# A change to a kernel

A Trainium2 kernel in Tile. Each change is traced through the code before it is run; then its result is given, and at the end why.

## The inputs

From the reference program:

~~~python
D_MODEL = 1024
BATCH = 1
SEQ = 512
DEPTH = 2
CHUNK = 64
Q_BLOCK = 128
HEAD_DIM = 128
N_MIX_HEADS = D_MODEL // HEAD_DIM
MIX_WIDTH = N_MIX_HEADS * HEAD_DIM
A_HEADS = N_MIX_HEADS // 2
B_HEADS = N_MIX_HEADS - A_HEADS
C_HEADS = N_MIX_HEADS // 2
D_HEADS = N_MIX_HEADS - C_HEADS
A_HALF = HEAD_DIM // 2
A_W = A_HEADS * HEAD_DIM
B_W = B_HEADS * HEAD_DIM
C_W = C_HEADS * HEAD_DIM
D_W = D_HEADS * HEAD_DIM
CONV_W = 4
ROPE_THETA = 10000.0
RMS_EPS = 1e-6
PLE_DIM = 256
N_GROUPS = 4
EXPERTS_PER_GROUP = 4
N_EXPERTS = N_GROUPS * EXPERTS_PER_GROUP
TOP_K_IN_GROUP = 2
EXPERT_FF = D_MODEL // 2
EVEN_SPLITS = (A_W, A_W, A_W, B_W, B_W, B_W, B_W, B_HEADS, B_HEADS)
ODD_SPLITS = (C_W, C_W, C_W, C_W, C_HEADS, C_HEADS, D_W, D_W, D_W, D_HEADS)
EVEN_IN = sum(EVEN_SPLITS)
ODD_IN = sum(ODD_SPLITS)
kernel_name = 'hybrid_chunk_causal_trunk'
_first_inputs = setup_inputs
_narrow_inputs = setup_inputs
~~~

The reference program's inputs, by name, type and shape:

~~~text
x: float32 [1, 512, 1024]
p: float32 [2, 1, 512, 256]
norm_mix: float32 [2, 1024]
norm_ffn: float32 [2, 1024]
norm_final: float32 [1024]
ab_w_in: float32 [1, 1024, 3592]
ab_w_out: float32 [1, 1024, 1024]
a_lam_q1: float32 [1, 64]
a_lam_k1: float32 [1, 64]
a_lam_q2: float32 [1, 64]
a_lam_k2: float32 [1, 64]
a_subln: float32 [1, 128]
b_conv: float32 [1, 4, 1024]
b_igate_bias: float32 [1, 4]
b_fgate_bias: float32 [1, 4]
b_norm: float32 [1, 128]
cd_w_in: float32 [1, 1024, 3596]
cd_w_out: float32 [1, 1024, 1024]
c_conv: float32 [1, 4, 1536]
c_a_log: float32 [1, 4]
c_dt_bias: float32 [1, 4]
c_norm: float32 [1, 128]
d_fgate_bias: float32 [1, 4]
moe_w_group: float32 [2, 1024, 4]
moe_b_group: float32 [2, 4]
moe_w_router: float32 [2, 1024, 16]
moe_b_router: float32 [2, 16]
moe_w_gate: float32 [2, 16, 1024, 512]
moe_w_up: float32 [2, 16, 1024, 512]
moe_w_down: float32 [2, 16, 512, 1024]
ple_w_gate: float32 [2, 1024, 1024]
ple_w_proj: float32 [2, 256, 1024]
~~~

## The kernel

This version passes the check below. Parts that the changes do not touch are left out, as marked.

~~~python
import math
from contextlib import ExitStack
import concourse.bass as bass
import concourse.tile as tile
from concourse import mybir
from concourse._compat import with_exitstack
F32 = mybir.dt.float32
F32R = mybir.dt.float32r
BF = mybir.dt.bfloat16
I32 = mybir.dt.int32
AF = mybir.ActivationFunctionType
OP = mybir.AluOpType
AX = mybir.AxisListType
S = 512
DM = 1024
T = 4
KD = 8
NH = 4
HD = 128
NE = 16
FF = 512
EPS = 1e-6
NEG = -1e30
NX = 7
C_ID, C_IOTA, C_I16, C_E128, C_ONE, C_PIDX, C_GLOB = 0, 128, 256, 272, 288, 289, 296
C_MT, C_CH, C_LT, C_SEL, C_LOAD = 296, 424, 552, 680, 896
C_MN, C_COS, C_SIN, C_EVEN = 1192, 1704, 2216, 1536
C_BAND, C_MP, C_MS, C_ODD, C_END = 2728, 3624, 3752, 1152, 3880
P_SUB, P_BN, P_CN, P_CB, P_CC, P_GE, P_GO, P_RB, P_END = 0, 1, 2, 3, 35, 83, 86, 89, 91
RINGS = (0, 1, 2, 1, 0, 2, 1, 0, 2, 1)
RAW, SPLIT, LOW, MORE = 3, 4, 4, 3
AHEAD = (2, 2)
RB = {"v": 4, "w": 8, "c0": 10, "c1": 10}
PB = {"m": 4, "w": 4}
ODD_ORDER = ["C0", "C1", "V", "D0", "C2", "C3", ("C0", "C1"), "D1", ("D0", "C2"), "D2", "D3", ("C3", "D1", "D2", "D3")]
EVEN_OUT = [(0, 1, 2, 3), (4, 5, 6, 7)]
def _head(name):
    return int(name[1]) + (NH if name[0] == "D" else 0)
def _outs(heads):
    return [("out", nh, heads[i], heads[i + 1]) for nh in range(2) for i in range(0, len(heads), 2)]
def _layer_units(layer):
    if layer == 0:
        u = [("T", 2, k) for k in range(4)] + [("gates", 0)]
        for n in range(NH):
            u += [("F", 0, n), ("F", 1, n)]
        u += [("T", 5, k) for k in range(4)] + [("T", 6, k) for k in range(4)]
        for n in range(NH):
            u += [("F", 3, n), ("F", 4, n)]
        for heads in EVEN_OUT:
            u += _outs(heads)
    else:
        u = [("gates", 1)]
        for o in ODD_ORDER:
            if o == "V":
                u += [("T", 8, k) for k in range(4)]
            elif isinstance(o, tuple):
                u += _outs([_head(n) for n in o])
            else:
                u += [("F", i, int(o[1])) for i in ((0, 1, 2, 3) if o[0] == "C" else (6, 7))]
    if len(u) % 2:
        u += [("pad",)]
    u += [("router", layer), ("p", layer), ("pp", 0), ("pp", 1)]
    for e in range(NE + 1):
        u += [(m, e, k) if e < NE else ("pad",) for m in ("gate", "up") for k in range(4)]
        u += [("down", e - 1, k) if e else ("pad",) for k in range(4)]
    for nh in range(2):
        u += [("pg", nh, k) for k in range(4)]
    return u
UNITS = _layer_units(0) + _layer_units(1)
FIRST = [UNITS.index(("router", l)) // 2 + 2 for l in range(2)]
@with_exitstack
def tile_hybrid_trunk(ctx, tc, x, wst, gains, small, lam, cst, out, stop=None):
    nc = tc.nc
    def pool_(name, bufs, **k):
        return tc.tile_pool(name=name, bufs=bufs, reuse_waits="tile", **k)
    const = ctx.enter_context(pool_("const", 1))
    st = ctx.enter_context(pool_("st", 2))
    dram = ctx.enter_context(tc.tile_pool(name="dram", bufs=1, space=bass.MemoryType.DRAM))
    mm = nc.tensor.matmul
    act = nc.scalar.activation
    stt = nc.vector.scalar_tensor_tensor
    ts = nc.vector.tensor_scalar
    tt = nc.vector.tensor_tensor
    nc.scalar.preload_act_table_set("natural_log_exp_and_others")
    h = const.tile([128, T, DM], F32, name="h")
    sm = const.tile([128, P_END], F32, name="sm")
    cs = const.tile([128, C_GLOB], F32, name="cs")
    ident = cs[:, C_ID:C_ID + 128]
    iota = cs[:, C_IOTA:C_IOTA + 128]
    epsc = const.tile([128, 1], F32, name="epsc")
    nc.vector.memset(epsc, EPS)
    onesm = const.tile([128, 128], F32, name="onesm")
    nc.vector.memset(onesm, 1.0)
    onesb = const.tile([128, 128], BF, name="onesb")
    nc.vector.memset(onesb, 1.0)
    identb = const.tile([128, 128], BF, name="identb")
    maskc = const.tile([128, 128], BF, name="maskc")
    maskq = const.tile([128, 128], BF, name="maskq")
    ltri = const.tile([128, 128], BF, name="ltri")
    sel = const.tile([36, NH, 128], F32R, name="sel")
    class W:
        psum = None
        banks = {}
        ring = ""
        xtp = None
        pos = 0
        next = 0
        loaded = {}
        more = None
        rings = None
        turn = 0
    rawp = ctx.enter_context(pool_("rawp", RAW))
    wp = ctx.enter_context(pool_("wp", SPLIT))
    gp = ctx.enter_context(pool_("gp", 1))
    xt = [None, None]
    def room(cx):
        W.xtp = cx.enter_context(pool_("xt", 1))
    def transposed():
        xt[:] = [W.xtp.tile([128, KD, S], F32R, name="xt" + i) for i in "hl"]
    def banks(cx, **n):
        W.psum = cx.enter_context(pool_("psum", 1, space=bass.MemoryType.PSUM))
        W.banks = n
        W.ring = "w"
    def pm(shape):
        return W.psum.tile(shape, F32, name="m", bufs=W.banks["m"])
    def pw(shape):
        n = W.ring if W.ring in W.banks else "w"
        return W.psum.tile(shape, F32, name=n, bufs=W.banks[n])
    def gain_bc(i):
        g = gp.tile([128, DM], F32, name="gbc")
        nc.sync.dma_start(out=g, in_=gains[i:i + 1, :].to_broadcast([128, DM]))
        return g
    def load(src, eng=None, pool=None):
        ring = pool or rawp
        if W.rings and not pool:
            ring = W.rings[W.turn % len(W.rings)]
            W.turn += 1
        r = ring.tile([128, 2, 1024], F32, name="raw")
        (eng or nc.sync).dma_start(out=r, in_=src)
        return r
    def split(src, a=None):
        hi = wp.tile([128, 1024], F32R, name="whi")
        nc.scalar.copy(hi, src)
        lo = wp.tile([128, 1024], F32R, name="wlo")
        nc.vector.tensor_sub(lo, src, hi.bitcast(F32))
        if a:
            return (hi.rearrange("p (a b) -> p a b", a=a), lo.rearrange("p (a b) -> p a b", a=a))
        return hi, lo
    def ahead(eng=None, pool=None):
        c = W.next
        W.loaded[c] = load(wst[c], eng, pool)
        W.next += 1
    def load_x(t):
        nc.sync.dma_start(out=h[:, t, :], in_=x[t * 128:(t + 1) * 128, :])
    load_x(0)
    nc.sync.dma_start(out=cs, in_=cst[:, :C_GLOB])
    gain = gain_bc(0)
    ahead()
    for t in range(1, T):
        load_x(t)
    nc.sync.dma_start(out=sm, in_=small)
    nc.vector.tensor_copy(identb, ident)
    def unit(kind, a=None):
        while UNITS[W.pos][0] == "pad":
            W.pos += 1
        assert UNITS[W.pos][0] == kind, (UNITS[W.pos], kind)
        c, half = divmod(W.pos, 2)
        if c not in W.loaded:
            W.next = c
            ahead()
        W.pos += 1
        return split(W.loaded[c][:, half, :], a)
    def mm3(ps, l, r, start, stop):
        mm(ps, l[0], r[0], start=start, stop=False)
        mm(ps, l[0], r[1], start=False, stop=False)
        mm(ps, l[1], r[0], start=False, stop=stop)
    def norm_tile(pool, t, gbc, xn=None):
        ss = st.tile([128, 2], F32, name="nss", bufs=4)
        if xn is None:
            xn = pool.tile([128, DM], F32, name="xn")
        act(xn, h[:, t, :], AF.Square, accum_out=ss[:, 0:1])
        act(ss[:, 1:2], ss[:, 0:1], AF.Ln, bias=epsc, scale=1.0 / DM)
        act(ss[:, 0:1], ss[:, 1:2], AF.Exp, scale=-0.5)
        stt(xn, h[:, t, :], ss[:, 0:1], gbc, op0=OP.mult, op1=OP.mult)
        return xn
    def to_T(src, t):
        for half in range(2):
            ps = pw([128, 4, 128])
            for d in range(4):
                k = 4 * half + d
                nc.tensor.transpose(ps[:, d, :], src[:, k * 128:(k + 1) * 128], ident)
            o = (slice(None), slice(4 * half, 4 * half + 4), slice(t * 128, (t + 1) * 128))
            nc.scalar.copy(xt[0][o], ps)
            nc.vector.tensor_sub(xt[1][o], ps, xt[0][o].bitcast(F32))
    def proj_f(w, parts=1):
        ps = pm([128, S])
        for i in range(parts):
            c = slice(i * S // parts, (i + 1) * S // parts)
            for k in range(KD):
                mm3(ps[:, c], (w[0][:, k, :], w[1][:, k, :]), (xt[0][:, k, c], xt[1][:, k, c]), k == 0, k == KD - 1)
        return ps
    def proj_t(emit):
        ps = [pm([128, 512]) for _ in range(T)]
        for i in range(4):
            w = unit("T", 2)
            for t in range(T):
                c = slice(t * 128, (t + 1) * 128)
                for j in range(2):
                    k = 2 * i + j
                    mm3(ps[t], (xt[0][:, k, c], xt[1][:, k, c]), (w[0][:, j, :], w[1][:, j, :]), k == 0, k == 7)
        for t in range(T):
            emit(t, ps[t])
    def values(v):
        def emit(t, ps):
            for n in range(NH):
                nc.scalar.copy(v[n][:, t, :HD], ps[:, n * 128:(n + 1) * 128])
        proj_t(emit)
    def conv_silu(tmp, ps, wcol, o, scale=1.0):
        acc = tmp()
        act(acc, ps, AF.Copy, scale=sm[:, wcol + 3:wcol + 4])
        for j in range(1, 4):
            stt(acc[:, j:], ps[:, :S - j], sm[:, wcol + 3 - j:wcol + 4 - j], acc[:, j:], op0=OP.mult, op1=OP.add)
        e = tmp()
        nc.gpsimd.tensor_scalar(e, acc, -80.0, None, op0=OP.max)
        act(e, e, AF.Exp, scale=-1.0)
        act(e, e, AF.Ln, bias=1.0)
        act(e, e, AF.Exp, scale=-1.0)
        stt(o, acc, scale, e, op0=OP.mult, op1=OP.mult)
    def rows_split(r, rows):
        nc.vector.memset(r.bitcast(F32), 0.0)
        nc.scalar.copy(r[0:4, :], rows)
        nc.vector.tensor_sub(r[32:36, :], rows, r[0:4, :].bitcast(F32))
    def bcast(rows, n, which=None):
        ps = pw([128, S])
        mm(ps, (sel if which is None else which)[:, n, :], rows, start=True, stop=True)
        return ps
    def log_sigmoid_rows(r4, ps, r0, bias):
        f, a = r4(), r4()
        ts(f, ps[r0:r0 + 4, :], bias, None, op0=OP.add)
        ts(a, f, -1.0, None, op0=OP.mult)
        tt(a, a, f, op=OP.max)
        act(a, a, AF.Exp, scale=-1.0)
        act(a, a, AF.Ln, bias=1.0)
        stt(f, f, 0.0, a, op0=OP.min, op1=OP.subtract)
        return f, a
    def cols_of(c, rows):
        ps = pw([128, T, NH])
        for t in range(T):
            nc.tensor.transpose(ps[:, t, :], rows[:, t * 128:(t + 1) * 128], ident[:4, :4])
        nc.vector.tensor_copy(c, ps)
    def mean_ln(tmp, src, scale):
        sq = tmp()
        act(sq, src, AF.Square)
        ps = pw([128, S])
        mm(ps, onesm, sq, start=True, stop=True)
        l = tmp()
        act(l, ps, AF.Ln, bias=epsc, scale=scale)
        return l
    def out_proj(mix):
        m = len(mix)
        for nh in range(2):
            w = [unit("out", 2) for _ in range(m // 2)]
            for t in range(T):
                c = slice(t * 128, (t + 1) * 128)
                ps = pm([128, 512])
                for j in range(m):
                    x_, w_ = mix[j], w[j // 2]
                    mm3(ps, (x_[0][:, c], x_[1][:, c]), (w_[0][:, j % 2, :], w_[1][:, j % 2, :]), j == 0, j == m - 1)
                r = slice(nh * 512, (nh + 1) * 512)
                tt(h[:, t, r], h[:, t, r], ps, op=OP.add)
    def softmax_block(p, ps, n):
        nm = st.tile([128, 4], F32, name="nm", bufs=6)
        nc.vector.reduce_max(nm[:, 0:1], ps[:, :n], axis=AX.X)
        ts(nm[:, 1:2], nm[:, 0:1], -1.0, None, op0=OP.mult)
        act(p[:, :n], ps[:, :n], AF.Exp, bias=nm[:, 1:2], accum_out=nm[:, 2:3])
        nc.vector.reciprocal(nm[:, 3:4], nm[:, 2:3])
        return p, nm[:, 3:4]
    def put_T(wt, p, i):
        ps = pw([128, 4, 128])
        for j in range(i + 1):
            nc.tensor.transpose(ps[:, j, :], p[:, j * 128:(j + 1) * 128], ident)
        nc.scalar.copy(wt[:, :i + 1, i * 128:(i + 1) * 128], ps[:, :i + 1, :])
    def put_Tj(wt, p, i):
        ps = pw([128, 4, 128])
        for j in range(i + 1):
            nc.tensor.transpose(ps[:, j, :], p[:, j * 128:(j + 1) * 128], ident)
        for j in range(i + 1):
            nc.scalar.copy(wt[j][:, i * 128:(i + 1) * 128], ps[:, j, :])
    def pv(v, wt):
        o = pw([128, S])
        for j in range(T):
            w = wt[j] if isinstance(wt, list) else wt[:, j]
            mm(o[:, j * 128:], v[:, j, :HD], w[:, j * 128:], start=(j == 0), stop=(j == T - 1))
        return o
    yrow = dram.tile([NE * 128 + 1, DM], F32, name="yrow")
    xrow = dram.tile([S, DM], F32, name="xrow")
    def norm_T(g, more=None):
        with pool_("np", 4) as np_:
            xns = [norm_tile(np_, t, g) for t in range(T)]
            transposed()
            for t, xn in enumerate(xns):
                to_T(xn, t)
            if more:
                more(np_)
    def masks(pool):
        c2 = pool.tile([128, C_LOAD], F32, name="c2", bufs=1)
        nc.gpsimd.dma_start(out=c2, in_=cst[:, C_MT:C_MT + C_LOAD])
        nc.vector.tensor_copy(maskq, c2[:, 0:128])
        nc.vector.tensor_copy(maskc, c2[:, 128:256])
        nc.vector.tensor_copy(ltri, c2[:, 256:384])
        nc.vector.tensor_copy(sel, c2[:36, 384:896].rearrange("p (h c) -> p h c", h=NH))
    def finish(pool, src, bufs=7):
        hi = pool.tile([128, S], F32R, name="mixh", bufs=bufs)
        lo = pool.tile([128, S], F32R, name="mixl", bufs=bufs)
        nc.scalar.copy(hi, src)
        nc.vector.tensor_sub(lo, src, hi.bitcast(F32))
        return hi, lo
    def even_mixer():
        with ExitStack() as cx:
            room(cx)
            banks(cx, m=5, w=3)
            norm_T(gain, masks)
            mp = cx.enter_context(pool_("mp", 2))
            xp = cx.enter_context(pool_("xp", 2))
            tmp = lambda: mp.tile([128, S], F32, name="tmp", bufs=8)
            ce = mp.tile([128, C_EVEN], F32, name="ce", bufs=1)
            nc.gpsimd.dma_start(out=ce, in_=cst[:, C_MN:C_MN + C_EVEN])
            mn, cosb, sinb = ce[:, 0:S], ce[:, S:2 * S], ce[:, 2 * S:3 * S]
            cosb = cosb[:, None, :].to_broadcast([128, 2, S])
            sinb = sinb[:, None, :].to_broadcast([128, 2, S])
            acol = mp.tile([128, T, NH], F32, name="acol", bufs=1)
            ecol = mp.tile([128, T, NH], F32, name="ecol", bufs=1)
            mrs = mp.tile([36, S], F32R, name="mrs", bufs=1)
            lmb = st.tile([128, 4], F32, name="lmb", bufs=1)
            sgain = st.tile([128, 1], F32, name="sgain", bufs=1)
            nlam = lmb[:, 2:3]
            lm = mp.tile([128, 4, 64], F32, name="lm", bufs=1)
            nc.gpsimd.dma_start(out=lm, in_=lam[None].to_broadcast([128, 4, 64]))
            lmt = mp.tile([128, 2, 64], F32, name="lmt", bufs=1)
            tt(lmt, lm[:, 0:4:2, :], lm[:, 1:4:2, :], op=OP.mult)
            nc.vector.reduce_sum(lmb[:, 0:2], lmt, axis=AX.X)
            act(lmb[:, 0:2], lmb[:, 0:2], AF.Exp)
            lam_init = 0.8 - 0.6 * math.exp(-0.3 * 0)
            stt(lmb[:, 2:3], lmb[:, 0:1], -1.0, lmb[:, 1:2], op0=OP.mult, op1=OP.add)
            ts(lmb[:, 2:3], lmb[:, 2:3], -lam_init, None, op0=OP.add)
            ts(sgain, sm[:, P_SUB:P_SUB + 1], 1.0 - lam_init, None, op0=OP.mult)
            va = [mp.tile([128, T, HD + 1], F32, name="v", bufs=6) for _ in range(NH)]
            values(va)
            gps = proj_f(unit("gates", 8))
            r4 = lambda: tmp()[0:4, :]
            lf, ar = log_sigmoid_rows(r4, gps, 32, sm[32:36, P_GE:P_GE + 1])
            fc = r4()
            one4 = cs[0:4, C_ONE:C_ONE + 1].to_broadcast([4, S])
            nc.vector.tensor_tensor_scan(fc, one4, lf, 0.0, op0=OP.mult, op1=OP.add)
            stt(ar, gps[0:4, :], sm[0:4, P_GE:P_GE + 1], fc, op0=OP.add, op1=OP.subtract)
            mr = r4()
            nc.vector.tensor_tensor_scan(mr, one4, ar, 0.0, op0=OP.mult, op1=OP.max)
            cols_of(acol, ar)
            em = lf
            tt(em, fc, mr, op=OP.add)
            ts(em, em, -85.0, None, op0=OP.max)
            act(em, em, AF.Exp, scale=-1.0)
            rows_split(mrs, mr)
            cols_of(ecol, em)
            mix = []
            for n in range(NH):
                qk = mp.tile([128, 2, S], F32, name="qk")
                for i in range(2):
                    ps = proj_f(unit("F", 8))
                    act(qk[:, i, :], ps, AF.Copy, scale=0.125 if i == 0 else 1.0)
                sw = mp.tile([128, 2, S], F32, name="sw", bufs=1)
                for q in range(4):
                    nc.gpsimd.dma_start(out=sw[q * 32:(q + 1) * 32], in_=qk[(q ^ 1) * 32:(q ^ 1) * 32 + 32])
                nc.gpsimd.tensor_tensor(sw, sw, sinb, op=OP.mult)
                tt(qk, qk, cosb, op=OP.mult)
                tt(qk, qk, sw, op=OP.add)
                wt = mp.tile([128, 4, S], F32, name="wt", bufs=1)
                for i in range(T):
                    nk = 128 * (i + 1)
                    pr = []
                    for m in range(2):
                        ps = pw([128, S])
                        r = slice(64 * m, 64 * m + 64)
                        mm(ps[:, :nk], qk[r, 0, i * 128:(i + 1) * 128], qk[r, 1, :nk], start=True, stop=False)
                        mm(ps[:, nk - 128:nk], identb, maskc, start=False, stop=True)
                        pr.append(softmax_block(tmp(), ps, nk))
                    c1 = st.tile([128, 1], F32, name="c1", bufs=4)
                    tt(c1, pr[1][1], nlam, op=OP.mult)
                    ts(pr[1][0][:, :nk], pr[1][0][:, :nk], c1, None, op0=OP.mult)
                    stt(pr[0][0][:, :nk], pr[0][0][:, :nk], pr[0][1], pr[1][0][:, :nk], op0=OP.mult, op1=OP.add)
                    put_T(wt, pr[0][0], i)
                o = pv(va[n], wt)
                l = mean_ln(tmp, o, 1.0 / HD)
                act(l, l, AF.Exp, scale=-0.5)
                stt(l, o, sgain, l, op0=OP.mult, op1=OP.mult)
                mix.append(finish(xp, l))
            vb = [mp.tile([128, T, HD + 1], F32, name="v", bufs=6) for _ in range(NH)]
            for n in range(NH):
                nc.gpsimd.memset(vb[n][:, :, HD:], 1.0)
            values(vb)
            og = mp.tile([128, T, 512], F32, name="og", bufs=1)
            proj_t(lambda t, ps: ts(og[:, t, :], ps, -80.0, None, op0=OP.max))
            act(og, og, AF.Exp, scale=-1.0)
            act(og, og, AF.Ln, bias=1.0)
            act(og, og, AF.Exp, scale=-1.0)
            mixb = []
            for n in range(NH):
                qk = mp.tile([128, 2, S], F32, name="qk")
                q, k = qk[:, 0, :], qk[:, 1, :]
                conv_silu(tmp, proj_f(unit("F", 8)), P_CB + 4 * n, q)
                conv_silu(tmp, proj_f(unit("F", 8)), P_CB + 4 * (NH + n), k, HD ** -0.5)
                if n == NH - 1:
                    out_proj(mix)
                mb = bcast(mrs, n)
                at = mp.tile([128, 4, S], F32, name="wt", bufs=1)
                for j in range(T):
                    c = slice(j * 128, S)
                    stt(at[:, j, c], mb[:, c], acol[:, j, n:n + 1], mn[:, :S - j * 128], op0=OP.subtract, op1=OP.max)
                    act(at[:, j, c], at[:, j, c], AF.Exp, scale=-1.0)
                    ps = pw([128, S])
                    mm(ps[:, c], k[:, j * 128:(j + 1) * 128], q[:, c], start=True, stop=True)
                    tt(at[:, j, c], at[:, j, c], ps[:, c], op=OP.mult)
                nd = [pw([128, 2, HD + 1]) for _ in range(2)]
                for t in range(T):
                    for j in range(t + 1):
                        mm(nd[t // 2][:, t % 2, :], at[:, j, t * 128:(t + 1) * 128], vb[n][:, j, :],
                           start=(j == 0), stop=(j == t))
                dn = st.tile([128, 2, T], F32, name="dn")
                for i in range(2):
                    act(dn[:, 0, 2 * i:2 * i + 2], nd[i][:, :, HD], AF.Abs)
                tt(dn[:, 0, :], dn[:, 0, :], ecol[:, :, n], op=OP.max)
                nc.vector.reciprocal(dn[:, 0, :], dn[:, 0, :])
                o = tmp()
                o3 = o.rearrange("p (t d) -> p t d", t=T)
                sq = tmp()
                for t in range(T):
                    c = slice(t * 128, (t + 1) * 128)
                    ts(o[:, c], nd[t // 2][:, t % 2, :HD], dn[:, 0, t:t + 1], None, op0=OP.mult)
                    act(sq[:, c], o[:, c], AF.Square, accum_out=dn[:, 1, t:t + 1])
                act(dn[:, 1, :], dn[:, 1, :], AF.Ln, bias=epsc, scale=1.0 / HD)
                act(dn[:, 1, :], dn[:, 1, :], AF.Exp, scale=-0.5)
                for t in range(T):
                    stt(o3[:, t, :], o3[:, t, :], dn[:, 1, t:t + 1], og[:, t, n * 128:(n + 1) * 128],
                        op0=OP.mult, op1=OP.mult)
                ps = pw([128, T, 128])
                for t in range(T):
                    nc.tensor.transpose(ps[:, t, :], o3[:, t, :], ident)
                ps = ps.rearrange("p t d -> p (t d)")
                hi = xp.tile([128, S], F32R, name="mixh", bufs=7)
                lo = xp.tile([128, S], F32R, name="mixl", bufs=7)
                bn = sm[:, P_BN:P_BN + 1]
                act(hi, ps, AF.Copy, scale=bn)
                stt(lo, ps, bn, hi.bitcast(F32), op0=OP.mult, op1=OP.subtract)
                mixb.append((hi, lo))
            out_proj(mixb)
    def odd_mixer():
        with ExitStack() as cx:
            room(cx)
            banks(cx, **PB)
            norm_T(gain_bc(2))
            mp = cx.enter_context(pool_("mp", 2))
            xp = cx.enter_context(pool_("xp", 2))
            tmp = lambda: mp.tile([128, S], F32, name=W.ring, bufs=RB[W.ring])
            co = mp.tile([128, C_ODD], F32, name="co", bufs=1)
            nc.gpsimd.dma_start(out=co, in_=cst[:, C_BAND:C_BAND + C_ODD])
            band = lambda i: co[:, 128 * i:128 * i + 128][:, None, :].to_broadcast([128, T, 128])
            mpos = co[:, C_MP - C_BAND:C_MP - C_BAND + 128]
            mstr = co[:, C_MS - C_BAND:C_MS - C_BAND + 128]
            idb = ident[:, None, :].to_broadcast([128, T, 128])
            q3 = lambda a: a.rearrange("p (c i) -> p c i", c=T)
            blk = lambda a, c: a[:, c * 128:(c + 1) * 128]
            bcol = mp.tile([128, T, NH], F32, name="bcol", bufs=1)
            betc = mp.tile([128, T, NH], F32, name="betc", bufs=1)
            ktc = mp.tile([128, T, NH], F32, name="ktc", bufs=1)
            brs = mp.tile([36, S], F32R, name="brs", bufs=1)
            crs = mp.tile([36, S], F32R, name="crs", bufs=1)
            gps = proj_f(unit("gates", 8), 2)
            r4 = lambda: tmp()[0:4, :]
            one4 = cs[0:4, C_ONE:C_ONE + 1].to_broadcast([4, S])
            ea = st.tile([4, 1], F32, name="ea", bufs=1)
            act(ea, sm[0:4, P_GO + 1:P_GO + 2], AF.Exp)
            sp, sa = r4(), r4()
            ts(sp, gps[0:4, :], sm[0:4, P_GO:P_GO + 1], None, op0=OP.add)
            ts(sa, sp, -1.0, None, op0=OP.mult)
            tt(sa, sa, sp, op=OP.max)
            act(sa, sa, AF.Exp, scale=-1.0)
            act(sa, sa, AF.Ln, bias=1.0)
            stt(sp, sp, 0.0, sa, op0=OP.max, op1=OP.add)
            ts(sp, sp, ea, -1.0, op0=OP.mult, op1=OP.mult)
            for c in range(T):
                nc.vector.tensor_tensor_scan(blk(sa, c), blk(one4, c), blk(sp, c), 0.0, op0=OP.mult, op1=OP.add)
            cols_of(bcol, sa)
            rows_split(brs, sa)
            be = r4()
            ts(be, gps[32:36, :], -80.0, None, op0=OP.max)
            act(be, be, AF.Exp, scale=-1.0)
            act(be, be, AF.Ln, bias=1.0)
            act(be, be, AF.Exp, scale=-1.0)
            cols_of(betc, be)
            act(ktc, bcol, AF.Exp)
            tt(ktc, ktc, betc, op=OP.mult)
            lf, fc = log_sigmoid_rows(r4, gps, 64, sm[64:68, P_GO:P_GO + 1])
            nc.vector.tensor_tensor_scan(fc, one4, lf, 0.0, op0=OP.mult, op1=OP.subtract)
            rows_split(crs, fc)
            mix = {}
            def mixer_c(o_, n):
                q, k, v = tmp(), tmp(), tmp()
                pt = 1 if n else 2
                conv_silu(tmp, proj_f(unit("F", 8), pt), P_CC + 4 * n, q)
                conv_silu(tmp, proj_f(unit("F", 8), pt), P_CC + 4 * (NH + n), k)
                conv_silu(tmp, proj_f(unit("F", 8), pt), P_CC + 4 * (2 * NH + n), v)
                gc = tmp()
                nc.scalar.copy(gc, proj_f(unit("F", 8)))
                for src, sc in ((q, HD ** -0.5), (k, 1.0)):
                    l = mean_ln(tmp, src, 1.0)
                    act(l, l, AF.Exp, scale=-0.5)
                    stt(src, src, sc, l, op0=OP.mult, op1=OP.mult)
                bb = bcast(brs, n)
                dc = st.tile([128, 2, T], F32, name="dc")
                nc.vector.tensor_copy(dc[:, 0, :], bb[:, 127::128])
                tt(dc[:, 1, :], dc[:, 0, :], bcol[:, :, n], op=OP.subtract)
                act(dc, dc, AF.Exp)
                gn, gt, qd = tmp(), tmp(), tmp()
                for c in range(T):
                    stt(blk(gn, c), blk(bb, c), bcol[:, c, n:n + 1], mstr, op0=OP.subtract, op1=OP.max)
                    stt(blk(gt, c), blk(bb, c), bcol[:, c, n:n + 1], mpos, op0=OP.subtract, op1=OP.min)
                act(qd, bb, AF.Exp)
                act(gn, gn, AF.Exp, scale=-1.0)
                act(gt, gt, AF.Exp)
                tt(qd, qd, q, op=OP.mult)
                col = lambda a: a[:, :, None].to_broadcast([128, T, 128])
                ps = pw([128, T, 128])
                for c in range(T):
                    nc.tensor.transpose(ps[:, c, :], blk(k, c), ident)
                kt = tmp()
                nc.scalar.copy(q3(kt), ps)
                ps = pw([128, T, 128])
                for c in range(T):
                    nc.tensor.transpose(ps[:, c, :], blk(v, c), ident)
                vt = tmp()
                nc.scalar.copy(q3(vt), ps)
                ps = pw([128, T, 128])
                for c in range(T):
                    mm(ps[:, c, :], blk(k, c), blk(k, c), start=True, stop=True)
                for c in range(T):
                    stt(blk(gn, c), ps[:, c, :], betc[:, c, n:n + 1], blk(gn, c), op0=OP.mult, op1=OP.mult)
                ps = pw([128, T, 128])
                for c in range(T):
                    mm(ps[:, c, :], blk(k, c), blk(q, c), start=True, stop=True)
                tt(q3(gt), q3(gt), ps, op=OP.mult)
                ps = pw([128, T, 128])
                for c in range(T):
                    nc.tensor.transpose(ps[:, c, :], blk(gn, c), ident)
                at, ti, tv, xs = tmp(), tmp(), tmp(), tmp()
                nc.scalar.copy(q3(at), ps)
                tt(q3(ti), q3(gn), band(0), op=OP.mult)
                tt(q3(ti), q3(ti), idb, op=OP.add)
                ps = pw([128, T, 128])
                for c in range(T):
                    nc.tensor.transpose(ps[:, c, :], blk(ti, c), ident)
                nc.scalar.copy(q3(tv), ps)
                for i in range(1, 7):
                    ps = pw([128, T, 128])
                    for c in range(T):
                        mm(ps[:, c, :], blk(at, c), blk(ti, c), start=True, stop=True)
                    tt(q3(xs), ps, band(i), op=OP.mult)
                    if i < 6:
                        ps = pw([128, T, 128])
                        for c in range(T):
                            mm(ps[:, c, :], blk(tv, c), blk(xs, c), start=True, stop=True)
                        tt(q3(ti), q3(ti), ps, op=OP.add)
                    ps = pw([128, T, 128])
                    for c in range(T):
                        mm(ps[:, c, :], blk(xs, c), blk(tv, c), start=True, stop=True)
                    tt(q3(tv), q3(tv), ps, op=OP.add)
                u, w, tb = tmp(), tmp(), tmp()
                tt(q3(tb), q3(tv), col(betc[:, :, n]), op=OP.mult)
                ps = pw([128, T, 128])
                for c in range(T):
                    mm(ps[:, c, :], blk(tb, c), blk(vt, c), start=True, stop=True)
                nc.scalar.copy(q3(u), ps)
                tt(q3(tv), q3(tv), col(ktc[:, :, n]), op=OP.mult)
                ps = pw([128, T, 128])
                for c in range(T):
                    mm(ps[:, c, :], blk(kt, c), blk(tv, c), start=True, stop=True)
                nc.scalar.copy(q3(w), ps)
                kd = tmp()
                tt(q3(kd), q3(kt), col(dc[:, 1, :]), op=OP.mult)
                o = pw([128, T, 128])
                sn = None
                for c in range(T):
                    if c:
                        ps = pw([128, 128])
                        mm(ps, blk(w, c), sn, start=True, stop=True)
                        tt(blk(u, c), blk(u, c), ps, op=OP.subtract)
                        mm(o[:, c, :], sn, blk(qd, c), start=True, stop=False)
                    mm(o[:, c, :], blk(u, c), blk(gt, c), start=(c == 0), stop=True)
                    if c < T - 1:
                        ps = pw([128, 128])
                        mm(ps, blk(kd, c), blk(u, c), start=True, stop=True)
                        s2 = mp.tile([128, 128], F32, name="state")
                        if c:
                            stt(s2, sn, dc[:, 0, c:c + 1], ps, op0=OP.mult, op1=OP.add)
                        else:
                            nc.vector.tensor_copy(s2, ps)
                        sn = s2
                oo = o.rearrange("p c i -> p (c i)")
                l = mean_ln(tmp, oo, 1.0 / HD)
                e = tmp()
                nc.gpsimd.tensor_scalar(e, gc, -80.0, None, op0=OP.max)
                act(e, e, AF.Exp, scale=-1.0)
                act(e, e, AF.Ln, bias=1.0)
                stt(e, l, 0.5, e, op0=OP.mult, op1=OP.add)
                act(e, e, AF.Exp, scale=-1.0)
                stt(e, oo, sm[:, P_CN:P_CN + 1], e, op0=OP.mult, op1=OP.mult)
                tt(e, e, gc, op=OP.mult)
                mix[o_] = finish(xp, e, 5)
            def mixer_d(o_, n, vd):
                q, k = tmp(), tmp()
                act(q, proj_f(unit("F", 8)), AF.Copy, scale=HD ** -0.5)
# ... lines 621 to 634 left out
            for o in ODD_ORDER:
                W.ring = {"V": "v", "C0": "c0", "C1": "c1", "C2": "c0", "C3": "c1"}.get(o, "w")
                if o == "V":
                    vd = [q3(tmp()) for _ in range(NH)]
# ... lines 639 to 645 left out
    zero = const.tile([128, DM // 128], F32, name="zero")
    nc.vector.memset(zero, 0.0)
    nc.gpsimd.dma_start(out=yrow[NE * 128:, :].rearrange("o (p d) -> (o p) d", p=128), in_=zero)
    def moe(cx, low, layer):
        lowp = low.enter_context(pool_("low", LOW))
        kp_ = cx.enter_context(pool_("kp", 1, side="right"))
        W.more = cx.enter_context(pool_("more", MORE, side="right"))
        cw = kp_.tile([128, 2, T], F32, name="cw")
        rowi = kp_.tile([128, 2, T], I32, name="rowi")
        exi = kp_.tile([1, 8], I32, name="exi")
        exf = kp_.tile([1, 8], F32, name="exf")
        toki = kp_.tile([128, NE], I32, name="toki")
        tokx = kp_.tile([128, NX], F32, name="tokx")
        tokn = kp_.tile([128, 1], I32, name="tokn")
        cnt = kp_.tile([128, 1], F32, name="cnt")
        xloc = kp_.tile([128, 2, T], F32, name="xloc")
        pj = kp_.tile([128, T, DM], F32, name="pj")
        banks(cx, m=4, w=4)
        def gather(idx):
            xg = kp_.tile([128, DM], F32, name="xg", bufs=2)
            nc.gpsimd.indirect_dma_start(out=xg, out_offset=None, in_=xrow,
                                         in_offset=bass.IndirectOffsetOnAxis(ap=idx, axis=0))
            return xg
        with ExitStack() as rx:
            rp = rx.enter_context(pool_("ro", 1))
            room(rx)
            wr = unit("router", 8)
# ... lines 673 to 675 left out
            for t, xn in enumerate(xns):
                to_T(xn, t)
                nc.gpsimd.dma_start(out=xrow[t * 128:(t + 1) * 128, :], in_=xn)
            ps = pm([128, S])
            for half in range(2):
# ... lines 681 to 683 left out
            rl = rp.tile([20, S], F32, name="rl")
# ... lines 685 to 688 left out
            lg = rp.tile([128, T, 20], F32, name="lg")
# ... lines 690 to 692 left out
            def first_max(v, w, ii, name, one=None):
                m = rp.tile([128, T], F32, name=name + "m")
                nc.vector.reduce_max(m, v, axis=AX.X)
                b = lambda a: a[:, :, None].to_broadcast([128, T, w])
                o = rp.tile([128, T, w], F32, name=name + "o")
                tt(o, v, b(m), op=OP.is_equal)
                tt(o, o, ii, op=OP.mult)
                f = rp.tile([128, T], F32, name=name + "f")
# ... lines 701 to 707 left out
            pen = rp.tile([128, T, 4], F32, name="pen")
            ts(pen, go, -NEG, NEG, op0=OP.mult, op1=OP.add)
            ev = rp.tile([128, T, NE], F32, name="ev")
            tt(ev.rearrange("p t (g e) -> p t g e", g=4), lg[:, :, 4:20].rearrange("p t (g e) -> p t g e", g=4),
               pen[:, :, :, None].to_broadcast([128, T, 4, 4]), op=OP.add)
            o12 = rp.tile([128, 2, T, NE], F32, name="o12")
            m1, o1 = first_max(ev, NE, i16, "a", o12[:, 0])
            ev2 = rp.tile([128, T, NE], F32, name="ev2")
            stt(ev2, o1, 3 * NEG, ev, op0=OP.mult, op1=OP.add)
            m2, o2 = first_max(ev2, NE, i16, "b", o12[:, 1])
            ob = rp.tile([128, T, NE], BF, name="ob")
# ... lines 719 to 726 left out
            wb = rp.tile([128, 2, 2, T, NE], BF, name="wb")
            wx = rp.tile([128, 2, 2, T, NX], BF, name="wx")
# ... lines 729 to 733 left out
            om = rp.tile([128, 2, T, NE], F32, name="om", bufs=3)
            pos = rp.tile([128, 2, T], F32, name="pos")
            tt(om, o12, bj(pp[:, :T, :]), op=OP.mult)
            nc.vector.reduce_sum(pos, om, axis=AX.X)
            def tokens(at, w, n):
                wh = rp.tile([128, 2, T, 128], BF, name="wh")
                tp = pw([128, n])
                for t in range(T):
                    for j in range(2):
                        ts(wh[:, j, t, :], iota, at[:, j, t:t + 1], None, op0=OP.is_equal)
                        for m in range(2):
                            mm(tp, wh[:, j, t, :], w[:, j, m, t, :], start=(t + j + m == 0), stop=(t == T - 1 and j + m == 2))
                return tp
            nc.vector.tensor_copy(toki, tokens(pos, wb, NE))
            xg = [gather(toki[:, e:e + 1]) for e in range(2)]
            tot = rp.tile([128, NE], F32, name="tot")
            nc.vector.tensor_copy(tot, pp[:, T, :])
            ext = rp.tile([128, 2, NE], F32, name="ext")
# ... lines 752 to 756 left out
            xe = rp.tile([1, 8, NE], F32, name="xe")
# ... lines 758 to 763 left out
            rb = rp.tile([128, NE], F32, name="rb")
            tt(rb, ext[:, 1, :], ext[:, 0, :], op=OP.subtract)
            ts(rb, rb, 128.0, -128.0, op0=OP.mult, op1=OP.add)
            sums = rp.tile([128, 2, 2, T], F32, name="sums")
            for i, a in enumerate((e128, rb)):
                om = rp.tile([128, 2, T, NE], F32, name="om", bufs=3)
                tt(om, o12, a[:, None, None, :].to_broadcast([128, 2, T, NE]), op=OP.mult)
                nc.vector.reduce_sum(sums[:, i], om, axis=AX.X)
            over = rp.tile([128, 2, T], F32, name="over")
            rowf = rp.tile([128, 2, T], F32, name="rowf")
# ... lines 774 to 781 left out
            eqx = rp.tile([128, 2, T, NX], F32, name="eqx")
# ... lines 783 to 785 left out
            ge = rp.tile([128, 2, T, NX], F32, name="ge")
# ... lines 787 to 789 left out
            slot = rp.tile([128, 2, T], F32, name="slot")
# ... lines 791 to 799 left out
            pt = rp.tile([128, T, 4], F32, name="pt")
            tt(pt, lg[:, :, 0:4], b4(gm), op=OP.subtract)
            act(pt, pt, AF.Exp)
            ptop = rp.tile([128, T], F32, name="ptop")
            nc.vector.reduce_sum(ptop, pt, axis=AX.X)
            nc.vector.reciprocal(ptop, ptop)
            ee = rp.tile([128, T], F32, name="ee")
            tt(ee, m2, m1, op=OP.subtract)
            act(ee, ee, AF.Exp)
            er = rp.tile([128, T], F32, name="er")
# ... lines 810 to 822 left out
        with pool_("wk", 2) as wk:
            def turned(xg, emit):
                for half in range(2):
                    ps = pw([128, 4, 128])
                    for d in range(4):
                        k = 4 * half + d
                        nc.tensor.transpose(ps[:, d, :], xg[:, k * 128:(k + 1) * 128], ident)
                    emit(slice(4 * half, 4 * half + 4), ps)
            def split_x(e, xg):
                eh = wk.tile([128, KD, 128], F32R, name="eh")
                el = wk.tile([128, KD, 128], F32R, name="el")
                def emit(k, ps):
                    nc.scalar.copy(eh[:, k, :], ps)
                    nc.vector.tensor_sub(el[:, k, :], ps, eh[:, k, :].bitcast(F32))
                turned(xg, emit)
                return eh, el
            def swiglu(g, u):
                s = wk.tile([128, FF], F32, name="sg")
                ts(s, g, -80.0, None, op0=OP.max)
                act(s, s, AF.Exp, scale=-1.0)
                act(s, s, AF.Ln, bias=1.0)
                act(s, s, AF.Exp, scale=-1.0)
                tt(s, s, g, op=OP.mult)
                tt(s, s, u, op=OP.mult)
                ps = pw([128, 4, 128])
                for f in range(4):
                    nc.tensor.transpose(ps[:, f, :], s[:, f * 128:(f + 1) * 128], ident)
                return ps
            def split_h(ps):
                hh = wk.tile([128, 4, 128], F32R, name="hh")
                hl = wk.tile([128, 4, 128], F32R, name="hl")
                nc.scalar.copy(hh, ps)
                nc.vector.tensor_sub(hl, ps, hh.bitcast(F32))
                return hh, hl
# ... lines 857 to 860 left out
            for e in range(NE + 1):
# ... lines 862 to 877 left out
                if e:
# ... lines 879 to 884 left out
                    y = wk.tile([128, DM], F32, name="y")
# ... lines 886 to 888 left out
            for _ in range(2):
                ahead(pool=W.more)
            with tc.issue_after(put.ins):
                nx = nc.values_load(exi[0:1, NX:NX + 1], min_val=0, max_val=NX,
                                    skip_runtime_bounds_check_because="1024 places fill at most 7 further blocks")
            with tc.For_i(0, nx, 1) as xi:
                ex = nc.sync.value_load(exi[0:1, bass.ds(xi, 1)], min_val=0, max_val=NE - 1)
                xgx = gather(tokn)
                eq = wk.tile([128, NX], F32, name="eq", bufs=1)
                ef = wk.tile([128, 1], F32, name="ef", bufs=1)
# ... lines 899 to 904 left out
                def part(c, i, a=None):
                    if c not in raw:
                        raw[c] = load(src(c), pool=rawp)
                    return split(raw[c][:, i, :], a)
# ... lines 909 to 925 left out
                y = wk.tile([128, DM], F32, name="y")
                for nh in range(2):
                    nc.scalar.copy(y[:, nh * 512:(nh + 1) * 512], yp[nh])
                sc = wk.tile([128, 2, 2, 128], F32, name="sc", bufs=1)
                scT = wk.tile([128, T, 128], F32, name="scT", bufs=1)
# ... lines 931 to 946 left out
    def ple(cx, layer, cw, rowi, pj):
        room(cx)
        mp = cx.enter_context(pool_("pl", 1))
        for t in range(T):
            for j in range(2):
                yg = mp.tile([128, DM], F32, name="yg", bufs=8)
                last = nc.gpsimd.indirect_dma_start(
                    out=yg, out_offset=None, in_=yrow,
                    in_offset=bass.IndirectOffsetOnAxis(ap=rowi[:, j, t:t + 1], axis=0))
# ... lines 956 to 958 left out
            to_T(h[:, t, :], t)
        with tc.issue_after(last.ins):
            for _ in range(AHEAD[layer]):
                ahead(nc.gpsimd)
        for nh in range(2):
            w = [unit("pg", 2) for _ in range(4)]
            for t in range(T):
# ... lines 966 to 970 left out
                s = mp.tile([128, 512], F32, name="sg", bufs=3)
# ... lines 972 to 978 left out
    def finish_h():
        for t in range(T):
            nc.sync.dma_start(out=out[t * 128:(t + 1) * 128, :], in_=h[:, t, :])
    for layer in range(2):
        (odd_mixer if layer else even_mixer)()
        if stop == f"mix{layer}":
            return finish_h()
        with ExitStack() as cx:
            with ExitStack() as low:
                r = moe(cx, low, layer)
            ple(cx, layer, *r)
        if stop == f"ple{layer}":
            return finish_h()
    with pool_("np", 2) as np_:
        g = gain_bc(4)
        for t in range(T):
            nc.sync.dma_start(out=out[t * 128:(t + 1) * 128, :], in_=norm_tile(np_, t, g))
def _constants():
    import numpy as np
    c = np.zeros((128, C_END), np.float32)
    p = np.arange(128)[:, None]
# ... lines 1000 to 1025 left out
def _pack(i):
    import numpy as np
    f = {k: np.asarray(v) for k, v in i.items()}
    widths = {0: (512,) * 7 + (4, 4), 1: (512,) * 4 + (4, 4) + (512,) * 3 + (4,)}
# ... lines 1030 to 1090 left out
_NAMES = ["x", "wst", "gains", "small", "lam", "cst"]
def kernel(**inputs):
    import numpy as _np
    import concourse.bacc as _bacc
    import concourse.tile as _tile
    from concourse import mybir as _mybir
    from concourse.bass_utils import run_bass_kernel_spmd as _run
    packed = _pack(inputs)
    nc = _bacc.Bacc("TRN2", target_bir_lowering=False, num_devices=1)
    arrays, args = {}, []
    for name in _NAMES:
        a = _np.ascontiguousarray(packed[name])
        arrays[f"in_{name}_dram"] = a
        args.append(nc.dram_tensor(f"in_{name}_dram", a.shape, _mybir.dt.from_np(a.dtype), kind="ExternalInput").ap())
    args.append(nc.dram_tensor("out_0_dram", (S, DM), F32, kind="ExternalOutput").ap())
    with _tile.TileContext(nc) as tc:
        tile_hybrid_trunk(tc, *args)
    r = _run(nc, [arrays], core_ids=[0])
    return r.results[0]["out_0_dram"].reshape(1, S, DM)
~~~

## The check

Each version is built for the chip and then run in the instruction-level simulator with its race detector on. The run must end, and the outputs must be finite and agree with the reference within bounds. A version can fail by a data race, a semaphore race, a deadlock, NaN or inf, wrong values, a read of memory that it has not written, or a refusal by the build. The simulator fills memory that was never written with NaN and refuses most reads of bytes that still belong to an earlier tile. Tile gives a tile its slot at its first write; tiles of one tag take their slots in the order in which the code first writes them, while other ready work may be reordered; a deadlock over slots is found when the kernel is built.

## Change 1, to the kernel above

~~~diff
--- before.py
+++ after.py
@@ -30,7 +30,7 @@
 RINGS = (0, 1, 2, 1, 0, 2, 1, 0, 2, 1)
 RAW, SPLIT, LOW, MORE = 3, 4, 4, 3
 AHEAD = (2, 2)
-RB = {"v": 4, "w": 8, "c0": 10, "c1": 10}
+RB = {"v": 4, "w": 6, "c0": 7, "c1": 7}
 PB = {"m": 4, "w": 4}
 ODD_ORDER = ["C0", "C1", "V", "D0", "C2", "C3", ("C0", "C1"), "D1", ("D0", "C2"), "D2", "D3", ("C3", "D1", "D2", "D3")]
 EVEN_OUT = [(0, 1, 2, 3), (4, 5, 6, 7)]
@@ -457,6 +457,8 @@
         with ExitStack() as cx:
             room(cx)
             banks(cx, **PB)
+            nq = cx.enter_context(pool_("nq", 1)).tile([128, 2048], F32, name="nq")
+            nc.vector.memset(nq[:,0:1],0.0)
             norm_T(gain_bc(2))
             mp = cx.enter_context(pool_("mp", 2))
             xp = cx.enter_context(pool_("xp", 2))
~~~

### Trace

1. The diff has three edits.
 - `RB`: tag "w" goes from 8 to 6 slots, and tags "c0" and "c1" go from 10 to 7. These are the SBUF tiles `tmp` makes in `odd_mixer`, `[128, S]` F32, 2 KiB per partition each.
 - A new pool "nq" with one tile `[128, 2048]` F32, 8 KiB per partition, opened after `banks(cx, **PB)`.
 - `nc.vector.memset(nq[:,0:1],0.0)` writes its first column. No PSUM tag, semaphore or DRAM index changes.

2. Space. Does "nq" overflow SBUF? Pool "mp" loses 2 + 3 + 3 = 8 tiles of 2 KiB, which is 16 KiB, and "nq" adds 8 KiB, so the level with "mp" open falls by 8 KiB. During `norm_T`, "mp" is not open and "np" holds 4 tiles of 4 KiB, which is well below what "mp" held in the passing code. This closes.

3. The memset. It is a VectorE write of F32 into SBUF, one column, starting at partition 0: legal. Who reads `nq`? No printed line does, so the unwritten columns 1 to 2047 are never read. Its neighbours on VectorE touch other tiles. It closes on the absence of any reader.

4. Tag "w" in the gates part, with 6 slots. `banks` sets `W.ring = "w"`. First writes are `sp`, `sa`, `be`, `f`, `a`: five tiles in all. Five fit in six with no reuse needed. `mixer_d` also uses "w", but its body is partly left out, so its peak cannot be counted here.

5. Tag "c0" with 7 slots. `W.ring = {... "C0": "c0", "C1": "c1" ...}` and `name=W.ring, bufs=RB[W.ring]` give head C0 the seven-slot tag. A slot is taken at first write.
 - `conv_silu` for q: `acc`, `e`, then `q`, 3 live, leaving q.
 - For k: q, acc, e, k, 4 live. For v: 5 live, leaving q, k, v.
 - `nc.scalar.copy(gc, ...)`: q, k, v, gc, 4 live. `gc` is last read at `tt(e, e, gc, op=OP.mult)` near the end.
 - `mean_ln` adds `sq` and `l`: 6 live, back to 4.
 - `gn`, `gt`, `qd`: 7 live. All slots are full.

6. Does `nc.scalar.copy(q3(kt), ps)` already stick? It needs an eighth slot. The last read of `v` is its transpose, and the last reads of `q` and `k` are the `mm(ps[:, c, :], blk(k, c), blk(q, c), ...)` products. Those write PSUM tiles, not "c0" tiles. Ring "c0" is not in `PB`, so `pw` uses "w" with 4 banks; `bb` is free after `act(qd, bb, AF.Exp)`, and the four products (k transposed, v transposed, k·k, k·q) take four banks. PE may run ahead of the waiting copy, after which q, k, v are released. Live: gc, gn, gt, qd, 4; then `kt` and `vt` make 6. This point passes if the scheduler reorders.

7. The next first writes, in code order, are `at`, `ti`, `tv`, `xs`.
 - `nc.scalar.copy(q3(at), ps)`: gc, gn, gt, qd, kt, vt, at, 7 live.
 - `tt(q3(ti), q3(gn), band(0), op=OP.mult)` needs an eighth slot while it reads `gn`, so `gn` cannot be released before it.
 Can any other go? `gt` is read by `mm(o[:, c, :], blk(u, c), blk(gt, c), ...)`; `qd` by `mm(o[:, c, :], sn, blk(qd, c), ...)`; `kt` by the product for `w` and by `kd`; `vt` by the product for `u`; `at` by the loop over `i`; `gc` at the end. `u`, `w` and `kd` all depend on `tv`, or come after it in the tag's order. `tv` is built from `ti`. Each holder waits on work behind `ti`, and `ti` waits on a holder.

8. Does another order escape? Even if `ti` came before `at` and `gn` were freed, the doubling loop needs at, ti, tv and xs together, with gc, gt, qd, kt, vt still held: nine tiles. Nine exceeds 7 and fits the old 10. No reordering fits.

9. Remaining place: C1 uses "c1" with the same 7 and would meet the same cycle. C2 and C3 reuse the tags.

10. Weighing: the slot cycle at `ti` in head C0 is certain on every schedule, because nine tiles must be live in a seven-slot tag. The memset and the space close. The forecast is a deadlock over slots, found when the kernel is built.

Verdict before the run: it deadlocks (chance of passing: 2 in 100).

### Result

The version deadlocked.

~~~text
DeadlockException: Deadlock detected!
Tile gbc_13091 (needed by I-13092, InstDMACopy from kernel.py::131) is waiting for a slot of tag 'gbc' (without tag= or offset=, a tile's tag is its name) of pool 'gp' (bufs=1); all of that tag's slots are held by gbc_9212.
Tile c0_6763 (needed by I-6767, InstTensorTensor from kernel.py::558) is waiting for a slot of tag 'c0' (without tag= or offset=, a tile's tag is its name) of pool 'mp' (bufs=7); all of that tag's slots are held by c0_6658, c0_6713, c0_6714, c0_6715, c0_6733, c0_6740, c0_6762.
Tile raw_8713 (needed by I-8714, InstDMACopy from kernel.py::139) is waiting for a slot of tag 'raw' (without tag= or offset=, a tile's tag is its name) of pool 'rawp' (bufs=3); all of that tag's slots are held by raw_8174, raw_8494, raw_8564.
Tile m_8055 (needed by I-8056, InstMatmult from kernel.py::174) is waiting for a slot of tag 'm' (without tag= or offset=, a tile's tag is its name) of pool 'psum' (bufs=4); all of that tag's slots are held by m_7645, m_7687, m_7727, m_7770.
Tile whi_8458 (needed by I-8459, InstTensorCopy from kernel.py::143) is waiting for a slot of tag 'whi' (without tag= or offset=, a tile's tag is its name) of pool 'wp' (bufs=4); all of that tag's slots are held by whi_8051, whi_8093, whi_8133, whi_8176.
If the tiles on a line above must be live at the same time, raise bufs= for their tag or give some of them another tag.
  line 1108, in kernel: with _tile.TileContext(nc) as tc:
~~~

## Trying a fix

Steps 7 and 8 found it: c0_6763 at line 558 is `ti`, refused by seven held slots. Their nine-tile peak at `xs` sets the repair: nine slots for "c0", and for "c1", where C1 and C3 run the same body. "w" stays at 6.

~~~diff
--- before.py
+++ after.py
@@ -31,5 +31,5 @@
 RAW, SPLIT, LOW, MORE = 3, 4, 4, 3
 AHEAD = (2, 2)
-RB = {"v": 4, "w": 6, "c0": 7, "c1": 7}
+RB = {"v": 4, "w": 6, "c0": 9, "c1": 9}
 PB = {"m": 4, "w": 4}
 ODD_ORDER = ["C0", "C1", "V", "D0", "C2", "C3", ("C0", "C1"), "D1", ("D0", "C2"), "D2", "D3", ("C3", "D1", "D2", "D3")]
~~~

Nine slots hold gc, gt, qd, kt, vt, at, ti, tv and xs; q, k, v, gc, gn, gt, qd, kt and vt also make nine. Against the original, four tiles fewer free 8 KiB, exactly what "nq" takes, so space should close. The remaining risk is "w" at 6 in `mixer_d`, partly left out and possibly hidden behind the first deadlock; six are likely enough. Chance of passing: 77 in 100.

The patched version passed the check.

The run confirms that nine slots in "c0" and "c1" and six in "w" suffice; the patched version was not run on a chip. The forecast's guess about `mixer_d`, partly left out, held. It miscounts "q, k, v, gc, gn, gt, qd, kt and vt also make nine": `v` is last read before `vt` is written, leaving eight. The patch cures the fault and gives back two slots per head tag.

## Why change 1 failed

The rule comes from the message: a tile whose tag has all its slots held must wait, so a tag needs as many slots as it has tiles live at once. Where every holder still has a read that belongs to the waiting write or lies behind it, no order frees a slot. Before the change, `"c0": 10, "c1": 10` left one slot above the peak that `mixer_c` needs.

On a chip. The build stops while the instructions are being ordered, so no program exists and nothing reaches a chip.

The trace in hindsight. The forecast was right. Step 7 decided it, with the tile that waits and the seven that hold the slots; step 8's nine live tiles recount correctly and gave the patched version its size.

The result settles step 6's conditional "This point passes if the scheduler reorders": the wait came at `ti`, so `kt` and `vt` did get slots. Step 5's "6 live" in `mean_ln` is one too many: `sq` is last read by the product with `onesm`, before `l` is written from that product, so five are live. Nothing turns on it.

Step 4 rightly left the "w" peak open, because `mixer_d` is partly left out; the first message could not show six slots to be enough there, but the patched version passed with six. Step 9's second fault, C1 on seven "c1" slots, was not run on its own; the patched version has nine there.

To carry over. When a change lowers `bufs` for a tag shared by many work tiles, list in code order which tiles of that tag are still to be read at each new first write. If the count, with the new tile included, passes `bufs` and every holder waits on that write or on work behind it, the build deadlocks.
